# A change to a kernel

A Trainium2 kernel in Tile. Each change is traced through the code before it is run; then its result is given, and at the end why.

## The inputs

From the reference program:

~~~python
D_MODEL = 1024
BATCH = 1
SEQ = 512
DEPTH = 2
MLA_HEADS = 4
MLA_Q_LORA = 384
MLA_KV_LORA = 256
MLA_NOPE_DIM = 128
MLA_ROPE_DIM = 64
MLA_V_DIM = 128
MLA_WIDTH = MLA_HEADS * MLA_V_DIM
ROPE_THETA = 10000.0
Q_BLOCK = 128
MLSTM_HEADS = 4
MLSTM_HEAD_DIM = 64
MLSTM_WIDTH = MLSTM_HEADS * MLSTM_HEAD_DIM
MLSTM_CONV = 5
MLSTM_CHUNK = 64
FNET_GROUPS = 4
FNET_GROUP_DIM = 64
FNET_WIDTH = FNET_GROUPS * FNET_GROUP_DIM
MIX_WIDTH = MLA_WIDTH + MLSTM_WIDTH + FNET_WIDTH
IN_SPLITS = (MLA_Q_LORA, MLA_KV_LORA, MLA_ROPE_DIM, MLSTM_WIDTH, MLSTM_WIDTH, MLSTM_WIDTH, 4 * MLSTM_HEADS, FNET_WIDTH)
D_IN = MLA_Q_LORA + MLA_KV_LORA + MLA_ROPE_DIM + 3 * MLSTM_WIDTH + 4 * MLSTM_HEADS + FNET_WIDTH
D_FF = 2816
PLE_DIM = 256
EPS = 1e-6
kernel_name = 'hybrid_mla_mlstm_fnet_macaron_encoder'
~~~

The reference program's inputs, by name, type and shape:

~~~text
x: float32 [1, 512, 1024]
p: float32 [2, 1, 512, 256]
positions: int32 [1, 512]
ffn1_norm: float32 [2, 1024]
ffn1_w_gate: float32 [2, 1024, 2816]
ffn1_w_up: float32 [2, 1024, 2816]
ffn1_w_down: float32 [2, 2816, 1024]
mix_norm: float32 [2, 1024]
w_in: float32 [2, 1024, 1744]
mla_q_norm: float32 [2, 384]
mla_w_uq: float32 [2, 384, 768]
mla_kv_norm: float32 [2, 256]
mla_w_ukv: float32 [2, 256, 1024]
mlstm_conv_w: float32 [2, 5, 256]
mlstm_conv_b: float32 [2, 256]
mlstm_w_q: float32 [2, 4, 64, 64]
mlstm_w_k: float32 [2, 4, 64, 64]
mlstm_i_bias: float32 [2, 2, 4]
mlstm_f_bias: float32 [2, 2, 4]
mlstm_head_norm: float32 [2, 256]
mlstm_skip: float32 [2, 256]
fnet_w: float32 [2, 4, 64, 64]
fnet_b: float32 [2, 256]
w_out: float32 [2, 1024, 1024]
ffn2_norm: float32 [2, 1024]
ffn2_w_gate: float32 [2, 1024, 2816]
ffn2_w_up: float32 [2, 1024, 2816]
ffn2_w_down: float32 [2, 2816, 1024]
ple_gate_norm: float32 [2, 1024]
ple_w_gate: float32 [2, 1024, 1024]
ple_w_proj: float32 [2, 256, 1024]
ple_post_norm: float32 [2, 1024]
final_norm: float32 [1024]
~~~

## The kernel

This version passes the check below. Parts that the changes do not touch are left out, as marked.

~~~python
import math
from contextlib import ExitStack
import numpy as np
import concourse.bass as bass
import concourse.tile as tile
from concourse import mybir
from concourse._compat import with_exitstack
F32 = mybir.dt.float32
F32R = mybir.dt.float32r
I32 = mybir.dt.int32
AF = mybir.ActivationFunctionType
ALU = mybir.AluOpType
AX = mybir.AxisListType
P = 128
L = 2
D = 1024
T = 512
NT = T // P
NK = D // P
DFF = 2816
NF = DFF // P
QL = 384
KVL = 256
NH = 4
# ... lines 25 to 28 left out
CHUNK = 8 * P
MLA_SCALE = (128 + 64) ** -0.5
# ... lines 31 to 37 left out
NG = L * GW + 8
C_ID = 0
C_ID2 = C_ID + P
C_DFT = C_ID2 + 64
C_INV = C_DFT + 2 * P
C_SGN = C_INV + 1
C_N = C_SGN + 1
TWO_PI = 2.0 * math.pi
_c1 = math.floor(TWO_PI * 2 ** 9) / 2 ** 9
_c2 = math.floor((TWO_PI - _c1) * 2 ** 21) / 2 ** 21
_c3 = TWO_PI - _c1 - _c2
CH = {}
# ... lines 50 to 52 left out
    CH[name] = _n
# ... lines 54 to 68 left out
NCH = _n
@with_exitstack
def trunk(ctx: ExitStack, tc, xT, pT, pos, W, gains, cst, dftc, out):
    nc = tc.nc
    pools = lambda name, bufs, **kw: ctx.enter_context(tc.tile_pool(name=name, bufs=bufs, **kw))
    cp = pools("cp", 1)
    hp = pools("hp", 1)
# ... lines 76 to 84 stand in the diff
    nc.scalar.dma_start(cs, cst)
    gv = cp.tile([P, NG], F32, name="gv")
    nc.scalar.dma_start(gv, gains)
# ... lines 88 to 95 stand in the diff
        return gv[:, c:c + 1]
    def lo_of(lo, x, hi):
        V.tensor_tensor(lo, x, hi.bitcast(F32), op=ALU.subtract)
    def split(hi, lo, x):
        S.copy(hi, x)
        lo_of(lo, x, hi)
    def stream(l, c, width=CHUNK):
        raw = wp.tile([P, width], F32, tag="wraw", name="wraw", bufs=3)
        nc.sync.dma_start(raw, W[l, c, :, 0:width])
        hi = wp.tile([P, width], F32R, tag="whi", name="whi")
        lo = wp.tile([P, width], F32R, tag="wlo", name="wlo")
        split(hi, lo, raw)
        return hi, lo
    def mm3(o, wh, wl, xh, xl, first, last):
# ... lines 110 to 132 stand in the diff
        def add(self, x):
            if self.acc is None:
# ... lines 135 to 191 stand in the diff
            self.g, self.norm = g, Norm(D)
            self.hi, self.lo = [None] * NK, [None] * NK
        def chunk(self, m):
            xh = xp.tile([P, T], F32R, tag="xh", name="xh", bufs=NK)
            S.activation(xh, h[:, m], AF.Copy, scale=self.g(m))
            xl = xp.tile([P, T], F32R, tag="xl", name="xl", bufs=NK)
            V.scalar_tensor_tensor(xl, h[:, m], self.g(m), xh.bitcast(F32), op0=ALU.mult, op1=ALU.subtract)
            self.hi[m], self.lo[m] = xh, xl
            self.norm.add(h[:, m])
        def finish(self):
            self.rt = self.norm.tok()
            self.rb = self.norm.bc(self.rt)
    def blocks(o, hi, lo, st, base=0):
        for k in range(NK):
            b = slice((base + k) * P, (base + k + 1) * P)
            mm3(o, hi[:, b], lo[:, b], st.hi[k], st.lo[k], k == 0, k == NK - 1)
    def ffn(l, cgu, cd, st, nxt):
        with tc.tile_pool(name="ap", bufs=2) as ap:
            acts = []
            for f in range(NF):
                gh, gl = stream(l, cgu + 2 * f)
# ... lines 213 to 220 stand in the diff
                a = ap.tile([P, T], F32, tag="a", name="a")
                V.tensor_tensor(a, pu, t, op=ALU.mult)
                ah = ap.tile([P, T], F32R, tag="ah", name="ah", bufs=NF)
                al = ap.tile([P, T], F32R, tag="al", name="al", bufs=NF)
                split(ah, al, a)
# ... lines 226 to 232 stand in the diff
                        at = b // 8
                        cur = stream(l, cd + at)
                    c = slice((b % 8) * P, (b % 8 + 1) * P)
                    mm3(py, cur[0][:, c], cur[1][:, c], acts[f][0], acts[f][1], f == 0, f == NF - 1)
                y = ap.tile([P, T], F32, tag="t", name="t")
# ... lines 238 to 244 stand in the diff
            def t2(name, tag="t2", dt=F32):
                return mp.tile([P, T], dt, tag=tag, name=name, bufs=SLOTS[tag])
            def pair(name, tag):
                return t2(name + "h", tag, F32R), t2(name + "l", tag, F32R)
            def xpair():
                return (xp.tile([P, T], F32R, tag="xh", name="xh", bufs=NK),
                        xp.tile([P, T], F32R, tag="xl", name="xl", bufs=NK))
            def inT(i):
                wh, wl = stream(l, CH["inT"] + i)
                pt = bank()
# ... lines 255 to 279 stand in the diff
            S.activation(na, na, AF.Exp)
            S.activation(na, na, AF.Ln, bias=1.0)
            gp = mp.tile([P, NT, 2, 2, 32], F32, name="gp")
            V.memset(gp, 0.0)
            V.tensor_copy(gp[:, :, 0, :, 0:4], g16[:, :, 0:8].rearrange("p c (d h) -> p c d h", d=2))
            for d in range(2):
                V.scalar_tensor_tensor(gp[:, :, 1, d, 0:4], f8[:, :, 4 * d:4 * d + 4], 0.0, na[:, :, 4 * d:4 * d + 4],
# ... lines 287 to 307 stand in the diff
            b3 = bT.rearrange("p (c t) -> p c t", t=P)
            V.tensor_copy(mprev[0:32, 1:NT], m3[0:32, 0:NT - 1, P - 1])
            V.tensor_copy(mprev[32:64, 0:NT - 1], m3[32:64, 1:NT, 0])
            blm = mp.tile([64, NT], F32, name="blm")
            V.tensor_tensor(blm[0:32], b3[0:32, :, P - 1], m3[0:32, :, P - 1], op=ALU.subtract)
            V.tensor_tensor(blm[32:64], b3[32:64, :, 0], m3[32:64, :, 0], op=ALU.subtract)
# ... lines 314 to 345 stand in the diff
                    r = 32 * (j // 2) + 2 * (j % 2) + e
                    mm(pd[64 * e:64 * e + 64, 4 * j:4 * j + 4], ident[0:64, r:r + 1].to_broadcast([64, 64]), dec,
                       start=True, stop=True)
            decN = mp.tile([P, 4, NT], F32, name="decN")
            V.tensor_copy(decN, pd[:, 0:16].rearrange("p (j c) -> p j c", c=NT))
            xc, xcs, sg = [], [], []
            for j in range(2):
                pt = inT(j)
                mx = t2("mx")
# ... lines 355 to 357 left out
                for i in (0, 1, 3, 4):
                    a, b = max(0, 2 - i), T - max(0, i - 2)
                    V.scalar_tensor_tensor(acc[:, a:b], mx[:, a + i - 2:b + i - 2], gcol(l, "cw", 2 * i + j), acc[:, a:b],
                                           op0=ALU.mult, op1=ALU.add)
                x1 = t2("xc", "sx")
                S.activation(x1, acc, AF.Silu, bias=gcol(l, "cb", j))
                hl = pair("xc", "cx")
                split(hl[0], hl[1], x1)
# ... lines 366 to 377 stand in the diff
                for i, dst in ((0, qT), (1, kT)):
                    b = slice((2 * i + j) * P, (2 * i + j + 1) * P)
                    pt = bank("pm")
                    mm3(pt, swh[:, b], swl[:, b], xcs[j][0], xcs[j][1], True, True)
                    r = t2("qk", "m")
                    if i == 0:
# ... lines 384 to 386 left out
                    dst.append(r)
                b = slice((2 + j) * P, (3 + j) * P)
                pt = bank("pm")
                for c in range(NT):
                    ts = slice(c * P, (c + 1) * P)
                    mm3(pt[:, ts], xcs[j][0][:, ts], xcs[j][1][:, ts], swh[:, b], swl[:, b], True, True)
# ... lines 393 to 410 stand in the diff
                                       op0=ALU.mult, op1=ALU.subtract)
            dh, dl = [], []
            for i in range(2):
                raw = wp.tile([P, NT * NB], F32, tag="wraw", name="wraw", bufs=3)
                nc.sync.dma_start(raw, dftc[i])
                a = wp.tile([P, NT * NB], F32R, tag="whi", name="whi")
                b = wp.tile([P, NT * NB], F32R, tag="wlo", name="wlo")
# ... lines 418 to 424 stand in the diff
                for i in range(2):
                    pm = bank("pm")
                    mm(pm[:, 0:P], cs[:, C_DFT + i * P:C_DFT + (i + 1) * P], fw[:, j * P:(j + 1) * P], start=True, stop=True)
                    mh = mp.tile([P, P], F32R, tag="mh", name="mh", bufs=2)
                    ml = mp.tile([P, P], F32R, tag="ml", name="ml", bufs=2)
                    split(mh, ml, pm[:, 0:P])
                    pu = bank("pm")
# ... lines 432 to 442 left out
                S.copy(os[:, 0:NB], E2[1][:, 0:NB])
                y = t2("yf")
                fb = gcol(l, "fb", j)
                V.scalar_tensor_tensor(y[:, 0:HALF + 1], E2[0][:, 0:HALF + 1], fb, os[:, 0:HALF + 1],
                                       op0=ALU.add, op1=ALU.subtract)
                V.scalar_tensor_tensor(y[:, T - 1:HALF:-1], E2[0][:, 1:HALF], fb, os[:, 1:HALF],
# ... lines 449 to 549 stand in the diff
                S.activation(hv, hs[j], AF.Square)
# ... lines 551 to 557 stand in the diff
                    nc.tensor.transpose(pt[:, c * P:(c + 1) * P], hs[j][:, c * P:(c + 1) * P], ident)
                y = t2("ym")
                V.scalar_tensor_tensor(y, pt, gcol(l, "hn", j), xc[j], op0=ALU.mult, op1=ALU.add)
                V.tensor_tensor(y, y, sg[j], op=ALU.mult)
                ys[4 + j] = pair("y", "sx")
                split(*ys[4 + j], y)
            wvh, wvl = stream(l, CH["ukvv"])
            vs = []
            for c in range(NT):
                pt = bank()
                ts = slice(c * P, (c + 1) * P)
# ... lines 569 to 575 left out
            def up(wh, wl, base, src, rb):
                pt = bank()
                for j in range(len(src)):
                    b = slice((base + j) * P, (base + j + 1) * P)
                    mm3(pt, wh[:, b], wl[:, b], src[j][0], src[j][1], j == 0, j == len(src) - 1)
                f = t2("f")
                V.tensor_tensor(f, pt, rb, op=ALU.mult)
# ... lines 583 to 589 stand in the diff
                qh, ql = xpair()
                split(qh, ql, up(wh, wl, 2, cq, rqb))
                er = slice(64 * (hd % 2), 64 * (hd % 2) + 64)
# ... lines 593 to 599 stand in the diff
                    mm(pS, q2, krl[er], start=False, stop=False)
# ... lines 601 to 613 stand in the diff
                    for c in range(NT):
                        nc.tensor.transpose(pt[:, c * P:(c + 1) * P], Ps[c][:, kt * P:(kt + 1) * P], ident)
                    ph, pl = pair("p", "t2")
                    split(ph, pl, pt)
                    b = slice(hd * P, (hd + 1) * P)
# ... lines 619 to 640 stand in the diff
            wj = None
# ... lines 642 to 648 stand in the diff
                e = pp.tile([P, T], F32, tag="e", name="e", bufs=NK)
# ... lines 650 to 661 stand in the diff
                s = pp.tile([P, T], F32, tag="s", name="s")
                S.activation(s, t, AF.Sigmoid)
                V.tensor_tensor(s, s, es[m], op=ALU.mult)
                V.tensor_tensor(h[:, m], h[:, m], s, op=ALU.add)
                nxt(m)
    def stage(l, name):
# ... lines 668 to 677 stand in the diff
        mix(l, s_mix, s_f2)
        ffn(l, CH["f2gu"], CH["f2d"], s_f2, s_pl)
# ... lines 680 to 686 stand in the diff
            rb = nm.bc(nm.tok())
            for m in range(NK):
                o = sp.tile([P, T], F32, tag="o", name="o", bufs=2)
                V.scalar_tensor_tensor(o, h[:, m], gv[:, L * GW + m:L * GW + m + 1], rb, op0=ALU.mult, op1=ALU.mult)
                (nc.sync if m % 2 else nc.scalar).dma_start(out[:, m], o)
def _lhs(w):
# ... lines 693 to 699 left out
def _pack(a):
    W = np.zeros((L, NCH, P, CHUNK), np.float32)
    gains = np.zeros((P, NG), np.float32)
    for l in range(L):
# ... lines 704 to 715 left out
        cq, ckv, kr, mx, mv, mo, mif, fin = (w[:, o[i]:o[i + 1]] for i in range(8))
# ... lines 717 to 720 left out
        tiles = _lhs(np.concatenate([mx, mo, ckv, kr, kr, cq], 1))
        for i in range(10):
            put("inT", i, tiles[i])
# ... lines 724 to 732 left out
        for hd in range(NH):
# ... lines 734 to 761 left out
def _constants():
    cst = np.zeros((P, C_N), np.float64)
    cst[:, C_ID:C_ID + P] = np.eye(P)
    cst[:, C_ID2:C_ID2 + 64] = np.tile(np.eye(64), (2, 1))
    j = np.arange(64)
    a = 2 * np.pi * ((j[:, None] * j[None]) % 64) / 64
# ... lines 768 to 774 stand in the diff
    t, f = np.arange(T), np.arange(NB)
    a = 2 * np.pi * ((t[:, None] * f[None]) % T) / T
    dft = np.stack([_rhs(np.cos(a)), _rhs(np.sin(a))]).astype(np.float32)
    return cst.astype(np.float32), dft
def kernel(**inputs):
    import concourse.bacc as _bacc
# ... lines 781 to 784 left out
    cst, dft = _constants()
# ... lines 786 to 793 left out
    args = [nc.dram_tensor(f"in_{n}", v.shape, mybir.dt.from_np(v.dtype), kind="ExternalInput").ap()
            for n, v in arrays.items()]
    args.append(nc.dram_tensor("out_0", (P, NK, T), F32, kind="ExternalOutput").ap())
# ... lines 797 to 801 left out
~~~

## The check

Each version is built for the chip and then run in the instruction-level simulator with its race detector on. The run must end, and the outputs must be finite and agree with the reference within bounds. A version can fail by a data race, a semaphore race, a deadlock, NaN or inf, wrong values, a read of memory that it has not written, or a refusal by the build. The simulator fills memory that was never written with NaN and refuses most reads of bytes that still belong to an earlier tile. Tile gives a tile its slot at its first write; tiles of one tag take their slots in the order in which the code first writes them, while other ready work may be reordered; a deadlock over slots is found when the kernel is built.

## Change 1, to the kernel above

~~~diff
--- before.py
+++ after.py
@@ -76,9 +76,9 @@
     xp = pools("xp", 1)
     wp = pools("wp", 3)
     sp = pools("sp", 2)
-    ps = pools("ps", 5, space=bass.MemoryType.PSUM)
+    ps = pools("ps", 4, space=bass.MemoryType.PSUM)
     def bank(tag="ps"):
-        return ps.tile([P, T], F32, tag=tag, name=tag, bufs=5 if tag == "ps" else 3)
+        return ps.tile([P, T], F32, tag=tag, name=tag)
     mm = nc.tensor.matmul
     V, S, G = nc.vector, nc.scalar, nc.gpsimd
     cs = cp.tile([P, C_N], F32, name="cs")
@@ -88,8 +88,19 @@
     ident = cs[:, C_ID:C_ID + P]
     ones = cp.tile([P, 1], F32, name="ones")
     V.memset(ones, 1.0)
+    identr = cp.tile([P, P], F32R, name="identr")
     ident2 = cp.tile([P, 64], F32R, name="ident2")
-    S.copy(ident2, cs[:, C_ID2:C_ID2 + 64])
+    mask = cp.tile([P, 2 * P], F32R, name="mask")
+    def late_constants():
+        S.copy(identr, ident)
+        S.copy(ident2, cs[:, C_ID2:C_ID2 + 64])
+        m = sp.tile([P, T], F32, tag="sq", name="m", bufs=1)[:, 0:2 * P]
+        V.memset(m, 0.0)
+        for d in range(2):
+            b = m[:, d * P:(d + 1) * P]
+            sgn = 1 if d == 0 else -1
+            G.affine_select(b, b, pattern=[[sgn, P]], compare_op=ALU.is_ge, fill=-1e30, base=0, channel_multiplier=-sgn)
+        S.copy(mask, m)
     def gcol(l, name, i=0):
         o, _ = _G[name]
         c = l * GW + o + i
@@ -110,23 +121,19 @@
         mm(o, wh, xh, start=first, stop=False)
         mm(o, wh, xl, start=False, stop=False)
         mm(o, wl, xh, start=False, stop=last)
-    def rsqrt(v, n):
+    def rsqrt(y, v, n):
         s = sp.tile([P, n], I32, tag="rs_i", name="rs_i")
         V.tensor_single_scalar(s, v.bitcast(I32), 1, op=ALU.arith_shift_right)
-        y = sp.tile([P, n], I32, tag="rs_y", name="rs_y")
-        V.tensor_scalar(y, s, -1.0, 1597463007.0, op0=ALU.mult, op1=ALU.add)
-        y = y.bitcast(F32)
-        for _ in range(4):
+        g = sp.tile([P, n], I32, tag="rs_g", name="rs_g")
+        V.tensor_scalar(g, s, -1.0, 1597463007.0, op0=ALU.mult, op1=ALU.add)
+        g = g.bitcast(F32)
+        for i in range(3):
             a = sp.tile([P, n], F32, tag="rs_a", name="rs_a")
-            V.tensor_tensor(a, y, y, op=ALU.mult)
-            b = sp.tile([P, n], F32, tag="rs_b", name="rs_b")
-            V.tensor_tensor(b, a, v, op=ALU.mult)
-            c = sp.tile([P, n], F32, tag="rs_c", name="rs_c")
-            V.tensor_scalar(c, b, -0.5, 1.5, op0=ALU.mult, op1=ALU.add)
-            y2 = sp.tile([P, n], F32, tag="rs_y2", name="rs_y2")
-            V.tensor_tensor(y2, y, c, op=ALU.mult)
-            y = y2
-        return y
+            V.scalar_tensor_tensor(a, g, -0.5, g, op0=ALU.mult, op1=ALU.mult)
+            V.tensor_tensor(a, a, v, op=ALU.mult)
+            t = y if i == 2 else sp.tile([P, n], F32, tag="rs_y", name="rs_y")
+            V.scalar_tensor_tensor(t, a, 1.5, g, op0=ALU.add, op1=ALU.mult)
+            g = t
     class Norm:
         def __init__(self, n):
             self.n, self.acc = n, None
@@ -135,57 +142,53 @@
                 self.acc = sp.tile([P, T], F32, tag="sqacc", name="sqacc")
                 S.activation(self.acc, x, AF.Square)
             else:
-                sq = sp.tile([P, T], F32, tag="sq", name="sq")
+                sq = sp.tile([P, T], F32, tag="sq", name="sq", bufs=1)
                 S.activation(sq, x, AF.Square)
                 V.tensor_tensor(self.acc, self.acc, sq, op=ALU.add)
         def tok(self):
-            pt = bank()
+            pt = bank("pm")
             for c in range(NT):
                 mm(pt[:, c:c + 1], self.acc[:, c * P:(c + 1) * P], ones, start=True, stop=True)
             var = sp.tile([P, NT], F32, tag="var", name="var")
             V.tensor_scalar(var, pt[:, 0:NT], 1.0 / self.n, EPS, op0=ALU.mult, op1=ALU.add)
-            y = rsqrt(var, NT)
             r = sp.tile([P, NT], F32, tag="rtok", name="rtok", bufs=4)
-            V.tensor_copy(r, y)
+            rsqrt(r, var, NT)
             return r
-        def bc(self, r):
-            pb = bank()
+        def bc(self, r, scale=1.0):
+            pb = bank("pm")
             for c in range(NT):
                 mm(pb[:, c * P:(c + 1) * P], r[:, c:c + 1].to_broadcast([P, P]), ident, start=True, stop=True)
             rb = sp.tile([P, T], F32, tag="rbc", name="rbc", bufs=3)
-            S.copy(rb, pb)
+            S.activation(rb, pb, AF.Copy, scale=scale)
             return rb
     cosT = cp.tile([P, T], F32, name="cosT")
     sinT = cp.tile([P, T], F32, name="sinT")
-    def rope_tables():
-        with tc.tile_pool(name="rp", bufs=1) as rp:
-            pi = rp.tile([P, T], I32, name="pi")
-            nc.scalar.dma_start(pi, pos)
-            ang = rp.tile([P, T], F32, name="ang")
-            V.tensor_copy(ang, pi)
-            V.tensor_scalar(ang, ang, cs[:, C_INV:C_INV + 1], None, op0=ALU.mult)
-            k = rp.tile([P, T], F32, name="k")
-            V.tensor_scalar(k, ang, 1.0 / TWO_PI, None, op0=ALU.mult)
-            big = 1.5 * 2.0 ** 23
-            V.tensor_scalar(k, k, big, None, op0=ALU.add)
-            V.tensor_scalar(k, k, -big, None, op0=ALU.add)
-            k1 = rp.tile([P, T], F32, name="k1")
-            big1 = 1.5 * 2.0 ** 34
-            V.tensor_scalar(k1, k, big1, None, op0=ALU.add)
-            V.tensor_scalar(k1, k1, -big1, None, op0=ALU.add)
-            k0 = rp.tile([P, T], F32, name="k0")
-            V.tensor_tensor(k0, k, k1, op=ALU.subtract)
-            r = ang
-            for m, cc in ((k1, _c1), (k0, _c1), (k1, _c2), (k0, _c2), (k, _c3)):
-                V.scalar_tensor_tensor(r, m, -cc, r, op0=ALU.mult, op1=ALU.add)
-            V.tensor_scalar(r, r, math.pi, -math.pi, op0=ALU.min, op1=ALU.max)
-            sn = rp.tile([P, T], F32, name="sn")
-            S.activation(sn, r, AF.Sin)
-            sh = rp.tile([P, T], F32, name="sh")
-            S.activation(sh, r, AF.Sin, scale=0.5)
-            V.tensor_scalar(sinT, sn, cs[:, C_SGN:C_SGN + 1], None, op0=ALU.mult)
-            V.tensor_tensor(sh, sh, sh, op=ALU.mult)
-            V.tensor_scalar(cosT, sh, -2.0, 1.0, op0=ALU.mult, op1=ALU.add)
+    def rope_tables(tile):
+        pi = tile("pi", I32)
+        nc.scalar.dma_start(pi, pos)
+        r = tile("ang")
+        V.tensor_copy(r, pi)
+        V.tensor_scalar(r, r, cs[:, C_INV:C_INV + 1], None, op0=ALU.mult)
+        k = tile("k")
+        V.tensor_scalar(k, r, 1.0 / TWO_PI, None, op0=ALU.mult)
+        big = 1.5 * 2.0 ** 23
+        V.tensor_scalar(k, k, big, None, op0=ALU.add)
+        V.tensor_scalar(k, k, -big, None, op0=ALU.add)
+        k1 = tile("k1")
+        big1 = 1.5 * 2.0 ** 34
+        V.tensor_scalar(k1, k, big1, None, op0=ALU.add)
+        V.tensor_scalar(k1, k1, -big1, None, op0=ALU.add)
+        k0 = tile("k0")
+        V.tensor_tensor(k0, k, k1, op=ALU.subtract)
+        for m, cc in ((k1, _c1), (k0, _c1), (k1, _c2), (k0, _c2), (k, _c3)):
+            V.scalar_tensor_tensor(r, m, -cc, r, op0=ALU.mult, op1=ALU.add)
+        V.tensor_scalar(r, r, math.pi, -math.pi, op0=ALU.min, op1=ALU.max)
+        sn = tile("sn")
+        S.activation(sn, r, AF.Sin)
+        S.activation(r, r, AF.Sin, scale=0.5)
+        V.tensor_scalar(sinT, sn, cs[:, C_SGN:C_SGN + 1], None, op0=ALU.mult)
+        V.tensor_tensor(r, r, r, op=ALU.mult)
+        V.tensor_scalar(cosT, r, -2.0, 1.0, op0=ALU.mult, op1=ALU.add)
     h = hp.tile([P, NK, T], F32, name="h")
     class Stage:
         def __init__(self, g):
@@ -213,8 +216,10 @@
                 pg = bank()
                 blocks(pg, gh, gl, st)
                 uh, ul = stream(l, cgu + 2 * f + 1)
-                pu = bank()
+                pu = bank("pm")
                 blocks(pu, uh, ul, st)
+                if f == 0:
+                    st.finish()
                 t = ap.tile([P, T], F32, tag="t", name="t")
                 V.tensor_tensor(t, pg, st.rb, op=ALU.mult)
                 S.activation(t, t, AF.Silu)
@@ -226,7 +231,7 @@
                 acts.append((ah, al))
             cur, at = None, -1
             for m in range(NK):
-                py = bank()
+                py = bank("pm" if m % 2 else "ps")
                 for f in range(NF):
                     b = m * NF + f
                     if b // 8 != at:
@@ -238,7 +243,6 @@
                 V.tensor_tensor(y, py, st.rb, op=ALU.mult)
                 V.scalar_tensor_tensor(h[:, m], y, 0.5, h[:, m], op0=ALU.mult, op1=ALU.add)
                 nxt.chunk(m)
-            nxt.finish()
     def mix(l, st, nxt):
         with tc.tile_pool(name="mp", bufs=1) as mp:
             SLOTS = {"t2": 6, "w1": 6, "sx": 4, "cx": 4, "m": 6, "hs": 2, "lat": 10}
@@ -255,25 +259,33 @@
                 blocks(pt, wh, wl, st)
                 return pt
             ys = [None] * NK
+            if l == 0:
+                late_constants()
+            def tokens(first, n, width):
+                per = -(-NK // n)
+                pns = [bank() for _ in range(NT)]
+                for k in range(NK):
+                    if k % per == 0:
+                        wh, wl = stream(l, first + k // per, width * min(per, NK - k))
+                    b = slice((k % per) * width, (k % per + 1) * width)
+                    for c in range(NT):
+                        ts = slice(c * P, (c + 1) * P)
+                        xh, xl, pn = st.hi[k][:, ts], st.lo[k][:, ts], pns[c][:, 0:width]
+                        mm(pn, xh, wh[:, b], start=k == 0, stop=False)
+                        mm(pn, xh, wl[:, b], start=False, stop=False)
+                        mm(pn, xl, wh[:, b], start=False, stop=k == NK - 1)
+                return pns
             va = mp.tile([P, NT, NH, 65], F32, name="va")
             V.memset(va[:, :, :, 64:65], 1.0)
             g16 = mp.tile([P, NT, 16], F32, name="g16")
-            wn = [stream(l, CH["inN"] + i, w) for i, w in enumerate((816, 816, 544))]
             o = l * GW + _G["ifb"][0]
+            pns = tokens(CH["inN"], 3, 272)
+            st.finish()
             for c in range(NT):
-                pn = bank()
-                ts = slice(c * P, (c + 1) * P)
-                for k in range(NK):
-                    b = slice((k % 3) * 272, (k % 3 + 1) * 272)
-                    wh, wl = wn[k // 3]
-                    xh, xl = st.hi[k][:, ts], st.lo[k][:, ts]
-                    mm(pn[:, 0:272], xh, wh[:, b], start=k == 0, stop=False)
-                    mm(pn[:, 0:272], xh, wl[:, b], start=False, stop=False)
-                    mm(pn[:, 0:272], xl, wh[:, b], start=False, stop=k == NK - 1)
-                S.activation(va[:, c, :, 0:64], pn[:, 0:256].rearrange("p (h d) -> p h d", d=64), AF.Copy,
+                V.scalar_tensor_tensor(g16[:, c], pns[c][:, 256:272], st.rt[:, c:c + 1], gv[:, o:o + 16],
+                                       op0=ALU.mult, op1=ALU.add)
+                S.activation(va[:, c, :, 0:64], pns[c][:, 0:256].rearrange("p (h d) -> p h d", d=64), AF.Copy,
                              scale=st.rt[:, c:c + 1])
-                V.scalar_tensor_tensor(g16[:, c], pn[:, 256:272], st.rt[:, c:c + 1], gv[:, o:o + 16],
-                                       op0=ALU.mult, op1=ALU.add)
             f8 = g16[:, :, 8:16]
             na = mp.tile([P, NT, 8], F32, name="na")
             V.scalar_tensor_tensor(na, f8, -1.0, f8, op0=ALU.mult, op1=ALU.min)
@@ -287,21 +299,22 @@
                                        op0=ALU.min, op1=ALU.subtract)
             def row(name):
                 return t2(name, "w1")[0:64]
+            zrow = mp.tile([64, P], F32, name="zrow")
+            V.memset(zrow, 0.0)
             pq = bank("pm")
             for c in range(NT):
                 nc.tensor.transpose(pq[:, c * P:(c + 1) * P], gp[:, c].rearrange("p q d h -> p (q d h)"), ident)
             iT, lfT = row("iT"), row("lfT")
             S.copy(iT, pq[0:64])
             V.tensor_copy(lfT, pq[64:128])
-            mT, bT, msk = row("mT"), row("bT"), row("msk")
-            V.memset(msk, 1.0)
-            V.memset(msk[0:32].rearrange("p (c t) -> p c t", t=P)[:, :, 0], 0.0)
-            V.memset(msk[32:64].rearrange("p (c t) -> p c t", t=P)[:, :, P - 1], 0.0)
+            mT, bT = row("mT"), row("bT")
             for d in range(2):
                 q = slice(32 * d, 32 * d + 32)
                 v = slice(None) if d == 0 else slice(None, None, -1)
                 V.tensor_tensor_scan(mT[q, v], lfT[q, v], iT[q, v], 0.0, op0=ALU.add, op1=ALU.max)
-                V.tensor_tensor_scan(bT[q, v], msk[q, v], lfT[q, v], 0.0, op0=ALU.mult, op1=ALU.add)
+                for c in range(NT):
+                    bc, lc = bT[q, c * P:(c + 1) * P], lfT[q, c * P:(c + 1) * P]
+                    V.tensor_tensor_scan(bc[:, v], zrow[q], lc[:, v], 0.0, op0=ALU.add, op1=ALU.add)
             mprev = mp.tile([64, NT], F32, name="mprev")
             V.memset(mprev, 0.0)
             m3 = mT.rearrange("p (c t) -> p c t", t=P)
@@ -314,32 +327,30 @@
             dec = mp.tile([64, NT], F32, name="dec")
             V.tensor_tensor(dec, blm, mprev, op=ALU.add)
             S.activation(dec, dec, AF.Exp)
+            qhl = mp.tile([P, T], F32R, name="qhl")
+            rhl = mp.tile([P, T], F32R, name="rhl")
             qa, qb = t2("qa"), t2("qb")
-            V.tensor_tensor(qa[0:64], iT, bT, op=ALU.subtract)
-            V.tensor_tensor(qa[64:128].rearrange("p (c t) -> p c t", t=P), qa[0:64].rearrange("p (c t) -> p c t", t=P),
-                            blm.unsqueeze(2).to_broadcast([64, NT, P]), op=ALU.add)
-            rT = row("rT")
-            V.tensor_tensor(rT, bT, mT, op=ALU.subtract)
-            V.tensor_tensor(qb[64:128].rearrange("p (c t) -> p c t", t=P), rT.rearrange("p (c t) -> p c t", t=P),
-                            mprev.unsqueeze(2).to_broadcast([64, NT, P]), op=ALU.add)
+            V.tensor_tensor(iT, iT, bT, op=ALU.subtract)
+            V.tensor_tensor(bT, bT, mT, op=ALU.subtract)
+            for z, d in ((iT, qhl), (bT, rhl)):
+                S.copy(d[0:64], z)
+                lo_of(d[64:128], z, d[0:64])
             V.tensor_scalar(qb[0:64], mT, -1.0, None, op0=ALU.mult)
-            rhl = mp.tile([P, T], F32R, name="rhl")
-            S.copy(rhl[0:64], rT)
-            lo_of(rhl[64:128], rT, rhl[0:64])
+            for q, z, w in ((qa, iT, blm), (qb[64:128], bT, mprev)):
+                V.tensor_tensor(q[0:64].rearrange("p (c t) -> p c t", t=P), z.rearrange("p (c t) -> p c t", t=P),
+                                w.unsqueeze(2).to_broadcast([64, NT, P]), op=ALU.add)
             cols = []
-            for q, z in enumerate((qa, qb)):
+            for n, z in ((1, qa), (2, qb)):
                 pq = bank("pm")
+                w = 64 * n
                 for c in range(NT):
-                    nc.tensor.transpose(pq[:, c * P:(c + 1) * P], z[:, c * P:(c + 1) * P], ident)
-                src = pq.rearrange("p (c a d h) -> p c a d h", a=2, d=2, h=32)[:, :, :, :, 0:4]
-                for a in range(2):
-                    dst = mp.tile([P, NT, 2, 4], F32, name="col%d%d" % (q, a))
-                    if q == 0 and a == 0:
-                        V.tensor_copy(dst, src[:, :, a])
-                    else:
-                        S.activation(dst, src[:, :, a], AF.Exp)
+                    nc.tensor.transpose(pq[:, c * w:(c + 1) * w], z[0:w, c * P:(c + 1) * P], ident[0:w, 0:w])
+                src = pq[:, 0:NT * w].rearrange("p (c a d h) -> p c a d h", a=n, d=2, h=32)[:, :, :, :, 0:4]
+                for a in range(n):
+                    dst = mp.tile([P, NT, 2, 4], F32, name="col%d%d" % (n, a))
+                    S.activation(dst, src[:, :, a], AF.Exp)
                     cols.append(dst)
-            colN, wsN, emN, wstN = cols
+            wsN, emN, wstN = cols
             pd = bank("pm")
             for j in range(4):
                 for e in range(2):
@@ -366,12 +377,6 @@
                 V.tensor_scalar(x1, x1, gcol(l, "skip", j), None, op0=ALU.mult)
                 xc.append(x1)
                 xcs.append(hl)
-            for j in range(2):
-                pt = inT(2 + j)
-                s = t2("sg", "sx")
-                V.tensor_tensor(s, pt, st.rb, op=ALU.mult)
-                S.activation(s, s, AF.Sigmoid)
-                sg.append(s)
             swh, swl = stream(l, CH["small"], 768)
             qT, kT, kN = [], [], []
             for j in range(2):
@@ -393,18 +398,110 @@
                 r = t2("kN", "m")
                 S.copy(r, pt)
                 kN.append(r)
+            Cst = [mp.tile([P, NT, 2, 65], F32, name="cst%d" % j) for j in range(2)]
+            for d in range(2):
+                order = (0, 1, 2) if d == 0 else (3, 2, 1)
+                for j in range(2):
+                    kw = t2("kw").rearrange("p (c h e) -> p c h e", c=NT, h=2)
+                    V.tensor_tensor(kw, kN[j].rearrange("p (c h e) -> p c h e", c=NT, h=2),
+                                    wsN[:, :, d, 2 * j:2 * j + 2].unsqueeze(3).to_broadcast([P, NT, 2, 64]), op=ALU.mult)
+                    pu = bank("pm")
+                    for i, c in enumerate(order):
+                        for e in range(2):
+                            mm(pu[64 * e:64 * e + 64, 65 * i:65 * i + 65], kw[:, c, e], va[:, c, 2 * j + e],
+                               start=True, stop=True)
+                    step = 1 if d == 0 else -1
+                    for i, c in enumerate(order):
+                        u = pu[:, 65 * i:65 * i + 65]
+                        if i == 0:
+                            V.tensor_copy(Cst[j][:, c + step, d], u)
+                        else:
+                            V.scalar_tensor_tensor(Cst[j][:, c + step, d], Cst[j][:, c, d],
+                                                   decN[:, 2 * d + j, c:c + 1], u, op0=ALU.mult, op1=ALU.add)
+            hs = [t2("hs", "hs") for _ in range(2)]
+            for hd in range(NH):
+                j, e = hd // 2, hd % 2
+                er = slice(64 * e, 64 * e + 64)
+                pS = bank("pm")
+                for c in range(NT):
+                    ts = slice(c * P, (c + 1) * P)
+                    mm(pS[:, ts], kT[j][er, ts], qT[j][er, ts], start=True, stop=True)
+                hN = mp.tile([P, 2, NT, 65], F32, tag="hN", name="hN", bufs=2)
+                for d in range(2):
+                    pr = bank("pm")
+                    one = ident2[:, 32 * d + hd:32 * d + hd + 1].to_broadcast([P, P])
+                    mm(pr, one, rhl, start=True, stop=False)
+                    for c in range(NT):
+                        ts = slice(c * P, (c + 1) * P)
+                        mm(pr[:, ts], qhl[:, ts], one, start=False, stop=False)
+                        mm(pr[:, ts], identr, mask[:, d * P:(d + 1) * P], start=False, stop=c == NT - 1)
+                    E = t2("E")
+                    S.activation(E, pr, AF.Exp)
+                    V.tensor_tensor(E, E, pS, op=ALU.mult)
+                    po = bank("pm")
+                    for c in range(NT):
+                        mm(po[:, 65 * c:65 * c + 65], E[:, c * P:(c + 1) * P], va[:, c, hd], start=True, stop=True)
+                    cc = (1, 2, 3) if d == 0 else (0, 1, 2)
+                    for c in cc:
+                        mm(po[:, 260 + 65 * (c - cc[0]):260 + 65 * (c - cc[0]) + 65], qT[j][er, c * P:(c + 1) * P],
+                           Cst[j][er, c, d], start=True, stop=True)
+                    ti = t2("ti")[:, 0:195].rearrange("p (c v) -> p c v", v=65)
+                    V.tensor_tensor(ti, po[:, 260:455].rearrange("p (c v) -> p c v", v=65),
+                                    wstN[:, cc[0]:cc[0] + 3, d, hd].unsqueeze(2).to_broadcast([P, 3, 65]), op=ALU.mult)
+                    pi3 = po[:, 0:260].rearrange("p (c v) -> p c v", v=65)
+                    V.tensor_tensor(hN[:, d, cc[0]:cc[0] + 3], pi3[:, cc[0]:cc[0] + 3], ti, op=ALU.add)
+                    lone = 0 if d == 0 else 3
+                    S.copy(hN[:, d, lone], pi3[:, lone])
+                den = sp.tile([P, 2, NT], F32, tag="den", name="den")
+                V.scalar_tensor_tensor(den, hN[:, :, :, 64], -1.0, hN[:, :, :, 64], op0=ALU.mult, op1=ALU.max)
+                V.tensor_tensor(den, den, emN[:, :, :, hd].rearrange("p c d -> p d c"), op=ALU.max)
+                V.reciprocal(den, den)
+                V.tensor_tensor(hN[:, :, :, 0:64], hN[:, :, :, 0:64], den.unsqueeze(3).to_broadcast([P, 2, NT, 64]),
+                                op=ALU.mult)
+                V.tensor_tensor(hs[j].rearrange("p (c e d) -> p c e d", c=NT, e=2)[:, :, e], hN[:, 0, :, 0:64],
+                                hN[:, 1, :, 0:64], op=ALU.add)
+            if l == 0:
+                rope_tables(lambda name, dt=F32: t2(name, "lat", dt))
+            def latent(first, n, gname, width, scale=1.0):
+                nm = Norm(width)
+                out = []
+                for j in range(n):
+                    pt = inT(first + j)
+                    f = t2("lat")
+                    V.tensor_tensor(f, pt, st.rb, op=ALU.mult)
+                    a, b = pair("lat", "lat")
+                    S.activation(a, f, AF.Copy, scale=gcol(l, gname, j))
+                    V.scalar_tensor_tensor(b, f, gcol(l, gname, j), a.bitcast(F32), op0=ALU.mult, op1=ALU.subtract)
+                    nm.add(f)
+                    out.append((a, b))
+                rt = nm.tok()
+                return out, rt, nm.bc(rt, scale)
+            def rope(src):
+                rot = t2("rot")
+                for q in range(4):
+                    nc.scalar.dma_start(rot[32 * q:32 * q + 32], src[32 * (q ^ 1):32 * (q ^ 1) + 32])
+                V.tensor_tensor(src, src, cosT, op=ALU.mult)
+                V.tensor_tensor(rot, rot, sinT, op=ALU.mult)
+                V.tensor_tensor(src, src, rot, op=ALU.add)
+                hl = pair("rope", "w1")
+                split(*hl, src)
+                return hl
+            ck, rk, rkb = latent(4, 2, "kvn", KVL)
+            pt = inT(6)
+            kr = t2("kr")
+            V.tensor_tensor(kr, pt, st.rb, op=ALU.mult)
+            krh, krl = rope(kr)
+            cq, _, rqb = latent(7, 3, "qn", QL, MLA_SCALE)
+            for j in range(2):
+                pt = inT(2 + j)
+                s = t2("sg", "sx")
+                V.tensor_tensor(s, pt, st.rb, op=ALU.mult)
+                S.activation(s, s, AF.Sigmoid)
+                sg.append(s)
             zs = [pair("z%d" % i, "lat") for i in range(2)]
-            wf = [stream(l, CH["inF"] + i) for i in range(2)]
+            pns = tokens(CH["inF"], 2, 256)
             for c in range(NT):
-                pn = bank()
-                ts = slice(c * P, (c + 1) * P)
-                for k in range(NK):
-                    b = slice((k % 4) * 256, (k % 4 + 1) * 256)
-                    wh, wl = wf[k // 4]
-                    xh, xl = st.hi[k][:, ts], st.lo[k][:, ts]
-                    mm(pn[:, 0:256], xh, wh[:, b], start=k == 0, stop=False)
-                    mm(pn[:, 0:256], xh, wl[:, b], start=False, stop=False)
-                    mm(pn[:, 0:256], xl, wh[:, b], start=False, stop=k == NK - 1)
+                pn = pns[c]
                 zh, zl = (z[:, (c % 2) * 256:(c % 2 + 1) * 256] for z in zs[c // 2])
                 S.activation(zh, pn[:, 0:256], AF.Copy, scale=st.rt[:, c:c + 1])
                 V.scalar_tensor_tensor(zl, pn[:, 0:256], st.rt[:, c:c + 1], zh.bitcast(F32),
@@ -418,7 +515,7 @@
                 split(a, b, raw)
                 dh.append(a)
                 dl.append(b)
-            fw = mp.tile([P, 2 * P], F32, name="fw")
+            fw = t2("fw")[:, 0:2 * P]
             nc.sync.dma_start(fw, W[l, CH["small"], :, 512:768])
             for j in range(2):
                 E2 = []
@@ -449,101 +546,6 @@
                                        op0=ALU.add, op1=ALU.add)
                 ys[6 + j] = pair("y", "cx")
                 split(*ys[6 + j], y)
-            def latent(first, n, gname, width):
-                nm = Norm(width)
-                out = []
-                for j in range(n):
-                    pt = inT(first + j)
-                    f = t2("lat")
-                    V.tensor_tensor(f, pt, st.rb, op=ALU.mult)
-                    a, b = pair("lat", "lat")
-                    S.activation(a, f, AF.Copy, scale=gcol(l, gname, j))
-                    V.scalar_tensor_tensor(b, f, gcol(l, gname, j), a.bitcast(F32), op0=ALU.mult, op1=ALU.subtract)
-                    nm.add(f)
-                    out.append((a, b))
-                rt = nm.tok()
-                return out, rt, nm.bc(rt)
-            def rope(src):
-                rot = t2("rot")
-                for q in range(4):
-                    nc.scalar.dma_start(rot[32 * q:32 * q + 32], src[32 * (q ^ 1):32 * (q ^ 1) + 32])
-                V.tensor_tensor(src, src, cosT, op=ALU.mult)
-                V.tensor_tensor(rot, rot, sinT, op=ALU.mult)
-                V.tensor_tensor(src, src, rot, op=ALU.add)
-                hl = pair("rope", "w1")
-                split(*hl, src)
-                return hl
-            ck, rk, rkb = latent(4, 2, "kvn", KVL)
-            pt = inT(6)
-            kr = t2("kr")
-            V.tensor_tensor(kr, pt, st.rb, op=ALU.mult)
-            krh, krl = rope(kr)
-            cq, _, rqb = latent(7, 3, "qn", QL)
-            Cst = [mp.tile([P, NT, 2, 65], F32, name="cst%d" % j) for j in range(2)]
-            for d in range(2):
-                order = (0, 1, 2) if d == 0 else (3, 2, 1)
-                for j in range(2):
-                    kw = t2("kw").rearrange("p (c h e) -> p c h e", c=NT, h=2)
-                    V.tensor_tensor(kw, kN[j].rearrange("p (c h e) -> p c h e", c=NT, h=2),
-                                    wsN[:, :, d, 2 * j:2 * j + 2].unsqueeze(3).to_broadcast([P, NT, 2, 64]), op=ALU.mult)
-                    pu = bank("pm")
-                    for i, c in enumerate(order):
-                        for e in range(2):
-                            mm(pu[64 * e:64 * e + 64, 65 * i:65 * i + 65], kw[:, c, e], va[:, c, 2 * j + e],
-                               start=True, stop=True)
-                    step = 1 if d == 0 else -1
-                    for i, c in enumerate(order):
-                        u = pu[:, 65 * i:65 * i + 65]
-                        if i == 0:
-                            V.tensor_copy(Cst[j][:, c + step, d], u)
-                        else:
-                            V.scalar_tensor_tensor(Cst[j][:, c + step, d], Cst[j][:, c, d],
-                                                   decN[:, 2 * d + j, c:c + 1], u, op0=ALU.mult, op1=ALU.add)
-            hs = [t2("hs", "hs") for _ in range(2)]
-            for hd in range(NH):
-                j, e = hd // 2, hd % 2
-                er = slice(64 * e, 64 * e + 64)
-                pS = bank("pm")
-                for c in range(NT):
-                    ts = slice(c * P, (c + 1) * P)
-                    mm(pS[:, ts], kT[j][er, ts], qT[j][er, ts], start=True, stop=True)
-                sS = t2("sS")
-                S.copy(sS, pS)
-                hN = mp.tile([P, 2, NT, 65], F32, tag="hN", name="hN", bufs=2)
-                for d in range(2):
-                    pr = bank("pm")
-                    mm(pr, ident2[:, 32 * d + hd:32 * d + hd + 1].to_broadcast([P, P]), rhl, start=True, stop=True)
-                    E = t2("E")
-                    E3 = E.rearrange("p (c t) -> p c t", t=P)
-                    V.tensor_tensor(E3, pr.rearrange("p (c t) -> p c t", t=P),
-                                    colN[:, :, d, hd].unsqueeze(2).to_broadcast([P, NT, P]), op=ALU.add)
-                    sgn = 1 if d == 0 else -1
-                    G.affine_select(E3, E3, pattern=[[0, NT], [sgn, P]], compare_op=ALU.is_ge, fill=-1e30, base=0,
-                                    channel_multiplier=-sgn)
-                    S.activation(E, E, AF.Exp)
-                    V.tensor_tensor(E, E, sS, op=ALU.mult)
-                    po = bank("pm")
-                    for c in range(NT):
-                        mm(po[:, 65 * c:65 * c + 65], E[:, c * P:(c + 1) * P], va[:, c, hd], start=True, stop=True)
-                    cc = (1, 2, 3) if d == 0 else (0, 1, 2)
-                    for c in cc:
-                        mm(po[:, 260 + 65 * (c - cc[0]):260 + 65 * (c - cc[0]) + 65], qT[j][er, c * P:(c + 1) * P],
-                           Cst[j][er, c, d], start=True, stop=True)
-                    ti = mp.tile([P, 3, 65], F32, tag="ti", name="ti", bufs=1)
-                    V.tensor_tensor(ti, po[:, 260:455].rearrange("p (c v) -> p c v", v=65),
-                                    wstN[:, cc[0]:cc[0] + 3, d, hd].unsqueeze(2).to_broadcast([P, 3, 65]), op=ALU.mult)
-                    pi3 = po[:, 0:260].rearrange("p (c v) -> p c v", v=65)
-                    V.tensor_tensor(hN[:, d, cc[0]:cc[0] + 3], pi3[:, cc[0]:cc[0] + 3], ti, op=ALU.add)
-                    lone = 0 if d == 0 else 3
-                    S.copy(hN[:, d, lone], pi3[:, lone])
-                den = sp.tile([P, 2, NT], F32, tag="den", name="den")
-                V.scalar_tensor_tensor(den, hN[:, :, :, 64], -1.0, hN[:, :, :, 64], op0=ALU.mult, op1=ALU.max)
-                V.tensor_tensor(den, den, emN[:, :, :, hd].rearrange("p c d -> p d c"), op=ALU.max)
-                V.reciprocal(den, den)
-                V.tensor_tensor(hN[:, :, :, 0:64], hN[:, :, :, 0:64], den.unsqueeze(3).to_broadcast([P, 2, NT, 64]),
-                                op=ALU.mult)
-                V.tensor_tensor(hs[j].rearrange("p (c e d) -> p c e d", c=NT, e=2)[:, :, e], hN[:, 0, :, 0:64],
-                                hN[:, 1, :, 0:64], op=ALU.add)
             for j in range(2):
                 h4 = hs[j].rearrange("p (g d) -> p g d", d=64)
                 hv = t2("hv")
@@ -551,7 +553,8 @@
                 ssq = sp.tile([P, 2 * NT], F32, tag="ssq", name="ssq")
                 V.tensor_reduce(ssq, hv.rearrange("p (g d) -> p g d", d=64), axis=AX.X, op=ALU.add)
                 V.tensor_scalar(ssq, ssq, 1.0 / 64, EPS, op0=ALU.mult, op1=ALU.add)
-                rr = rsqrt(ssq, 2 * NT)
+                rr = sp.tile([P, 2 * NT], F32, tag="rr", name="rr")
+                rsqrt(rr, ssq, 2 * NT)
                 V.tensor_tensor(h4, h4, rr.unsqueeze(2).to_broadcast([P, 2 * NT, 64]), op=ALU.mult)
                 pt = bank("pm")
                 for c in range(NT):
@@ -583,7 +586,7 @@
                 return f
             wh, wl = stream(l, CH["uqr"], 768)
             qr = [rope(up(wh, wl, 3 * i, cq, rqb)) for i in range(2)]
-            for hd in range(NH):
+            def scores(hd):
                 wh, wl = stream(l, CH["ukq"] + hd, 640)
                 kh, kl = xpair()
                 split(kh, kl, up(wh, wl, 0, ck, rkb))
@@ -593,7 +596,7 @@
                 Ps = []
                 for c in range(NT):
                     ts = slice(c * P, (c + 1) * P)
-                    pS = bank()
+                    pS = bank("pm")
                     mm3(pS, qh[:, ts], ql[:, ts], kh, kl, True, False)
                     q2, l2 = (z[er, ts] for z in qr[hd // 2])
                     mm(pS, q2, krh[er], start=False, stop=False)
@@ -601,13 +604,14 @@
                     mm(pS, l2, krh[er], start=False, stop=True)
                     mx = sp.tile([P, 1], F32, tag="mxs", name="mxs", bufs=4)
                     V.tensor_reduce(mx, pS, axis=AX.X, op=ALU.max, negate=True)
-                    V.tensor_scalar(mx, mx, MLA_SCALE, None, op0=ALU.mult)
                     pr = t2("prob", "m")
                     sm = sp.tile([P, 1], F32, tag="sms", name="sms", bufs=4)
-                    S.activation(pr, pS, AF.Exp, bias=mx, scale=MLA_SCALE, accum_out=sm)
+                    S.activation(pr, pS, AF.Exp, bias=mx, accum_out=sm)
                     V.reciprocal(sm, sm)
                     V.tensor_scalar(pr, pr, sm, None, op0=ALU.mult)
                     Ps.append(pr)
+                return Ps
+            def weighted(hd, Ps):
                 py = bank()
                 for kt in range(NT):
                     pt = bank()
@@ -619,22 +623,27 @@
                     mm3(py, vs[kt][0][:, b], vs[kt][1][:, b], ph, pl, kt == 0, kt == NT - 1)
                 ys[hd] = pair("y", "lat")
                 split(*ys[hd], py)
+            prev = scores(0)
+            for hd in range(1, NH):
+                cur = scores(hd)
+                weighted(hd - 1, prev)
+                prev = cur
+            weighted(NH - 1, prev)
             for m in range(NK):
                 wh, wl = stream(l, CH["out"] + m)
-                po = bank()
+                po = bank("pm" if m % 2 else "ps")
                 ks = (6, 7, 4, 5, 0, 1, 2, 3)
                 for i, k in enumerate(ks):
                     b = slice(k * P, (k + 1) * P)
                     mm3(po, wh[:, b], wl[:, b], ys[k][0], ys[k][1], i == 0, i == NK - 1)
                 V.tensor_tensor(h[:, m], h[:, m], po, op=ALU.add)
                 nxt.chunk(m)
-            nxt.finish()
     def ple(l, st, nxt):
         with tc.tile_pool(name="pp", bufs=2) as pp:
             raw = wp.tile([P, 2 * T], F32, tag="wraw", name="wraw", bufs=3)
             nc.sync.dma_start(raw, pT[l])
-            ph = pp.tile([P, 2 * T], F32R, name="ph", bufs=1)
-            pl = pp.tile([P, 2 * T], F32R, name="pl", bufs=1)
+            ph = wp.tile([P, 2 * T], F32R, tag="whi", name="whi")
+            pl = wp.tile([P, 2 * T], F32R, tag="wlo", name="wlo")
             split(ph, pl, raw)
             nm = Norm(D)
             es = []
@@ -642,7 +651,7 @@
             for m in range(NK):
                 if m % 4 == 0:
                     wj = stream(l, CH["proj"] + m // 4)
-                pe = bank()
+                pe = bank("pm" if m % 2 else "ps")
                 for j in range(2):
                     b = slice((2 * (m % 4) + j) * P, (2 * (m % 4) + j + 1) * P)
                     mm3(pe, wj[0][:, b], wj[1][:, b], ph[:, j * T:(j + 1) * T], pl[:, j * T:(j + 1) * T], j == 0, j == 1)
@@ -650,12 +659,13 @@
                 S.copy(e, pe)
                 nm.add(e)
                 es.append(e)
+            st.finish()
             rb = nm.bc(nm.tok())
             for m in range(NK):
                 V.scalar_tensor_tensor(es[m], es[m], gcol(l, "post", m), rb, op0=ALU.mult, op1=ALU.mult)
             for m in range(NK):
                 gh, gl = stream(l, CH["gate"] + m)
-                pg = bank()
+                pg = bank("pm" if m % 2 else "ps")
                 blocks(pg, gh, gl, st)
                 t = pp.tile([P, T], F32, tag="t", name="t")
                 V.tensor_tensor(t, pg, st.rb, op=ALU.mult)
@@ -668,10 +678,8 @@
         return Stage(lambda m: gcol(l, name, m))
     st = stage(0, "ffn1")
     for m in range(NK):
-        nc.sync.dma_start(h[:, m], xT[:, m])
+        nc.scalar.dma_start(h[:, m], xT[:, m])
         st.chunk(m)
-    st.finish()
-    rope_tables()
     for l in range(L):
         s_mix, s_f2, s_pl = stage(l, "mix"), stage(l, "ffn2"), stage(l, "pleg")
         ffn(l, CH["f1gu"], CH["f1d"], st, s_mix)
@@ -680,7 +688,6 @@
         if l + 1 < L:
             st = stage(l + 1, "ffn1")
             ple(l, s_pl, st.chunk)
-            st.finish()
         else:
             nm = Norm(D)
             ple(l, s_pl, lambda m: nm.add(h[:, m]))
@@ -768,7 +775,7 @@
     for i, f in enumerate((np.cos(a), np.sin(a))):
         for e in (0, 64):
             cst[e:e + 64, C_DFT + i * P + e:C_DFT + i * P + e + 64] = f / math.sqrt(64 * T)
-    inv = np.float32(1.0) / np.power(np.float32(10000.0), np.arange(0, 64, 2, dtype=np.float32) / np.float32(64))
+    inv = np.float32(1.0) / np.power(10000.0, np.arange(0, 64, 2) / 64).astype(np.float32)
     p = np.arange(P)
     cst[:, C_INV] = inv[p % 32]
     cst[:, C_SGN] = np.where(p % 64 < 32, -1, 1)
~~~

### Trace

1. The diff, in order.
- PSUM pool: tags `ps` and `pm` go from 5 and 3 banks to 4 and 4.
- `late_constants` fills `identr` and `ident2`, and fills `mask` through a `sq` tile.
- `rsqrt` writes into a given tile; three Newton steps; tag `rs_g`.
- `Norm`: `sq` has one buffer, `tok`/`bc` use `pm`, `bc` takes a scale.
- `rope_tables` takes a tile maker in place of pool `rp`.
- `ffn`, `mix`, `ple` call `st.finish()` themselves; several banks alternate tags.
- `tokens` holds four `ps` banks at once, for inN and inF.
- Gates: `zrow` scans per chunk, in-place `iT`/`bT`, `qhl`, `cols` of three.
- The mLSTM block and `latent` move ahead of the FNet block; `sg` moves; `fw` becomes a `t2` tile.
- The decay matrix is summed in PSUM with `mask`.
- `scores`/`weighted` are pipelined; MLA_SCALE moves into `rqb`.
- `ple` takes `ph`, `pl` from `wp`; `xT` loads go on the scalar queue; the power in `inv` is computed in float64.

2. PSUM total: both tags use the pool's `bufs=4`, so 4 + 4 = 8 banks, and the Trainium skill's PSUM page gives 8 per partition. It fits exactly.

3. `rsqrt`: `a = -0.5*g*g`, then `a*v`, then `(a+1.5)*g`; for i = 2 the target is `y`. That is the Newton step. In `tok`, `r` is written in the third trip before any read. Three steps from the integer seed suffice for fp32. Closed.

4. `late_constants`: is `ident2` or `mask` read before it is written? The call stands under `if l == 0` near the start of `mix`, and the readers come later in `mix`. The `sq` tile is cleared over its first 256 columns, selected by GpSimd in SBUF, then copied. The selection keeps t >= s for d = 0 and t <= s for d = 1, as the removed `affine_select` did. Closed.

5. Gates. The old scan multiplied its state by a mask that zeroed chunk starts; the new one starts each 128-column chunk at 0.0 and forms (0 + state) + lf. For d = 1, `zrow[32:64]` and `lc` both start at partition 32. `blm` and `mprev` are computed from `b3` and `m3` before `bT` is overwritten in place. `qa` is written on 0:64 only, and its transpose reads `z[0:64]` with `ident[0:64, 0:64]`; the output is [128, 64] per chunk. The rearrange with a = 1 splits 256 columns as 4·1·2·32. `qb` is written on both halves. Closed.

6. Decay sum. `mm(pr, one, rhl, start=True, stop=False)` covers the whole bank; then each chunk adds `qhl[:, ts]` transposed against `one`, and `identr` against `mask`, without start. The first matmul clears and sets the bits of all 512 columns, so later ones add, as the PSUM page of the Trainium skill describes. `ident2` holds two stacked 64-identities, so `one` picks hi plus lo. `E` is exp of (b − m)[t] + (i − b)[s] + mask, matching the old formula. `E` then multiplies by `pS` straight from PSUM: one PSUM input only. Closed.

7. `pm` in the mLSTM loop: `pS` lives across both d; `pr` dies at the Exp, `po` at the `S.copy`. At d = 1 at most pS, po, pr and one older bank are needed, all released by earlier code. Closed.

8. `tokens` for inN: four `ps` banks are written with k outermost, then `st.finish()` uses `pm`. The four are released by `g16` and `va`, which need only `st.rt`. No wait on a later `ps` bank. Closed.

9. Space in `mix`. Added: `qhl` 2048, `zrow` 512, `identr` 512, `mask` 1024, `rr` 64 = 4160 bytes. Removed: `fw` 1024, one `sq` buffer 2048, `ti` 780, `colN` 128 = 3980. Growth is about 180 bytes, less the dropped `rs_` tiles. Small.

10. `lat`, 10 slots by `SLOTS`. `rope_tables` at l = 0 takes pi, ang, k, k1, k0, sn: six, whose last readers are inside `rope_tables` itself. Those slots return.
`latent`: `f = t2("lat")` passes only a name, so it sits in tag `t2`; `a, b = pair("lat", "lat")` takes two `lat` slots per trip. `latent(4, 2, ...)` takes 2·2 = 4 for `ck`; `latent(7, 3, ...)` takes 3·2 = 6 for `cq`. Total 10, all full.

11. Is any of them free by `zs = [pair("z%d" % i, "lat") for i in range(2)]`, which now stands after both latents? That asks for 4 more, first written at `S.activation(zh, ...)` and the `zl` line, from c = 0. The readers of `cq` are `up(wh, wl, 3 * i, cq, rqb)` and `up(wh, wl, 2, cq, rqb)`; those of `ck` include `up(wh, wl, 0, ck, rkb)` in `scores(hd)` for hd = 0 to 3. All stand after the FNet block. So 10 tiles are live and z0's high half is an eleventh. In the old order `zs` came first and its FNet readers were finished before `ck` and `cq` asked for slots.

12. Could the scheduler run the `up` calls first, as ready work, and so free a slot? `up` begins with `pt = bank()`, tag `ps`. Tiles of one tag are first written in code order, so that bank follows the four `pns` of `tokens(CH["inF"], 2, 256)`, which hold all 4 `ps` slots. They are released only after `zh` and `zl` have been read out of them. For c = 0 the write of `zh` needs the `lat` slot. The chain is: z0 waits for a `ck` or `cq` tile; every such tile waits for `up`, at least one `uqr` or `scores` call; `up` waits for a `ps` bank; the `ps` banks wait for z0. The value loop before it also starts with `pt = bank()` and meets the same block; the left-out lines there cannot free `cq`, which the later calls still read. The cycle closes on every schedule.

13. Remaining places. `sx`: two `xc` and two `sg` fill four; `ys[4 + j]` asks after `xc[j]`, `sg[j]` are consumed, so two slots return. `m` has 6: qT, kT, kN fill it and are read before `prob`; two heads of `prob` need 8, but `scores(1)` is traced before `weighted(0)`. Its third `prob` then needs a slot that only `weighted(0)` frees, while `pS` of that trip is in `pm`, and `weighted` uses `ps`, so the work of `weighted(0)` may proceed out of order unless its own tags are blocked. That is not needed for the verdict, and comes later in the code than step 12. `ple`: `ph` and `wj` fit the three `whi` slots.

14. Ranking. The certain fault is the one of steps 10 to 12: 14 `lat` tiles wanted at once against 10 slots, tied to four held `ps` banks. No data is wrong before it; slots are assigned when the kernel is built, so the build should report a deadlock in layer 0, at the first write of `zs`. The `prob` slots of step 13 are a second, only possible, spot.

Verdict before the run: it deadlocks (chance of passing: 3 in 100).

### Result

The version deadlocked.

~~~text
DeadlockException: Deadlock detected!
Tile z0h_3607 (needed by I-3723, InstActivation from kernel.py::506) is waiting for a slot of tag 'lat' of pool 'mp' (bufs=10); all of that tag's slots are held by lath_3263, lath_3302, lath_3420, lath_3459, lath_3499, latl_3264, latl_3303, latl_3421, latl_3460, latl_3500.
Tile ps_3951 (needed by I-3952, InstMatmult from kernel.py::121) is waiting for a slot of tag 'ps' (without tag= or offset=, a tile's tag is its name) of pool 'ps' (bufs=4); all of that tag's slots are held by ps_3611, ps_3612, ps_3613, ps_3614.
Tile whi_3997 (needed by I-3999, InstTensorCopy from kernel.py::111) is waiting for a slot of tag 'whi' (without tag= or offset=, a tile's tag is its name) of pool 'wp' (bufs=3); all of that tag's slots are held by whi_3733, whi_3739, whi_3947.
Tile wraw_4284 (needed by I-4285, InstDMACopy from kernel.py::115) is waiting for a slot of tag 'wraw' (without tag= or offset=, a tile's tag is its name) of pool 'wp' (bufs=3); all of that tag's slots are held by wraw_3995, wraw_4049, wraw_4140.
If the tiles on a line above must be live at the same time, raise bufs= for their tag or give some of them another tag.
  line 804, in kernel: with _tile.TileContext(nc) as tc:
~~~

## Trying a fix

Steps 10 to 12 found this fault: `z0h_3607` is the eleventh `lat` request against ten `ck`/`cq` tiles, and `ps_3951` waits behind the four `pns`, `ps_3611` to `ps_3614`. Tag `m` suits `zs`: its qT, kT, kN readers precede FNet.

~~~diff
--- before.py
+++ after.py
@@ -499,5 +499,5 @@
                 S.activation(s, s, AF.Sigmoid)
                 sg.append(s)
-            zs = [pair("z%d" % i, "lat") for i in range(2)]
+            zs = [pair("z%d" % i, "m") for i in range(2)]
             pns = tokens(CH["inF"], 2, 256)
             for c in range(NT):
~~~

The four `zs` tiles take slots of the six in `m` once the mLSTM block, which needs no `ps` bank, has read them; the `pns` then drain. No space is added. `prob` now also waits for FNet, whose requests come first. Risks are the left-out FNet lines' tags, the total space, and step 13: `scores(1)` needs eight `m` slots, though `weighted(0)` can drain four through `ps` alone. Chance of passing: 72 in 100.

The patched version deadlocked.

~~~text
DeadlockException: Deadlock detected!
Tile uh_3764 (needed by I-3766, InstTensorCopy from kernel.py::111) is waiting for a slot of tag 'lat' of pool 'mp' (bufs=10); all of that tag's slots are held by lath_3263, lath_3302, lath_3420, lath_3459, lath_3499, latl_3264, latl_3303, latl_3421, latl_3460, latl_3500.
Tile whi_4286 (needed by I-4288, InstTensorCopy from kernel.py::111) is waiting for a slot of tag 'whi' (without tag= or offset=, a tile's tag is its name) of pool 'wp' (bufs=3); all of that tag's slots are held by whi_3733, whi_3739, whi_4142.
Tile ps_4148 (needed by I-4149, InstMatmult from kernel.py::121) is waiting for a slot of tag 'ps' (without tag= or offset=, a tile's tag is its name) of pool 'ps' (bufs=4); all of that tag's slots are held by ps_4001, ps_4025, ps_4057, ps_4070.
[cut]
~~~

### A second try, on top of the first

The first patch fell short: `z0h` is gone from the message, but `uh_3764`, taken by a left-out FNet line, also asks for tag `lat`. The same ten tiles hold it: `ck` has 2·2 = 4, `cq` 3·2 = 6. The four `ps` holders, `ps_4001` to `ps_4070`, are likely the banks of `up`, whose `f` must follow FNet's tiles in `t2`; so the last readers of `cq` do not run. `whi` is held by three. The rest is cut. The change set this off by moving both latents ahead of FNet. The repair must leave `lat` slots for FNet. Taking `cq` after FNet leaves 10 − 4 = 6, as many as the old order left beside `zs`, and adds no bytes; its first reader comes later still. `zs` stays in `m`.

~~~diff
--- before.py
+++ after.py
@@ -492,5 +492,4 @@
             V.tensor_tensor(kr, pt, st.rb, op=ALU.mult)
             krh, krl = rope(kr)
-            cq, _, rqb = latent(7, 3, "qn", QL, MLA_SCALE)
             for j in range(2):
                 pt = inT(2 + j)
@@ -547,4 +546,5 @@
                 ys[6 + j] = pair("y", "cx")
                 split(*ys[6 + j], y)
+            cq, _, rqb = latent(7, 3, "qn", QL, MLA_SCALE)
             for j in range(2):
                 h4 = hs[j].rearrange("p (g d) -> p g d", d=64)
~~~

FNet's `uh` and `ul` get six `lat` slots and return them before `cq` asks for six, so the cycle opens. `st` is still live there, and `rbc` still carries three tiles. `ys[0]` must wait for `scores(3)`, but then two `py` banks leave two `ps` slots for `up`. Remaining risks are `t2`, where `fw` now sits beside the left-out FNet tiles, the `prob` slots, and the space total. Chance of passing: 77 in 100.

The patched version passed the check.

The run confirms the two patches together; the patched version was not run on a chip. They cure the fault for the check. Moving `zs` to `m` was tested alone only against the first order, so its need is unproven. Given up: `cq` ahead of FNet, and `prob` waits on `zs`. "`scores(1)` needs eight `m` slots" is false: it asks for four, eight with `scores(0)`. "Through `ps` alone" omits `t2`. That `ps_4001` to `ps_4070` are banks of `up` is inferred, as the second message is cut; that `f` of `up` must follow FNet's `yf` in `t2` stands in the printed lines. The lines that take `uh` and `ul` are left out, so the second try could not count them: the message shows that `uh` asks for `lat`, its partner is inferred from the name, and the pass shows that six free slots are enough.

## Why change 1 failed

The deciding rule, from the check's text, is that a tile gets its slot at its first write, in code order within a tag. Before the change, `zs` asked for its `lat` slots ahead of both latents, and the FNet projection took one `ps` bank per chunk in place of four at once.

The runs showed a second claim on the same tag: the left-out FNet lines take a `u` pair in `lat`. Giving `zs` another tag therefore could not be enough, since `ck` and `cq` still filled the tag and the last readers of each were still held behind FNet. The rule for it is that tiles whose readers cannot run until a block has finished must leave, in each tag, the slots that the block needs live at once, its temporaries included. With `cq` after FNet and `zs` in `m`, only `ck` stands beside the `u` pair.

On a chip. The build stops while the instructions are being ordered, so no program exists and nothing reaches a chip.

The trace in hindsight. Steps 10 to 12 decided it, and the first message matches them. Step 14's "14 `lat` tiles wanted at once" counts `zs` but not the `u` pair of the left-out FNet lines, which the second message showed. One wording is false: step 8 says `g16` and `va` "need only `st.rt`", but the `g16` line also reads `gv[:, o:o + 16]`; nothing turns on it. Step 3's three Newton steps sufficing was a guess. The patched version keeps both `rsqrt` and the `scores`/`weighted` order, so step 13's possible `prob` stall did not block the build, and three steps met the check.

To carry over. When a block is moved within code that shares pool tags, recount each tag's live tiles in the new order, temporaries included, and check whether the readers that would free a slot themselves need a slot of any tag, a PSUM bank or an SBUF tile, that is held or claimed first by work waiting for that same slot.
